# Two-layer decoder with attention, gated recurrence and a squared-ReLU MLP

A Trainium2 kernel in Tile, and a series of changes to it. Each change is traced through the code, then its result is given.

The kernel runs two layers over 1056 tokens in two halves of 512 and 544 columns, with activations and weights split into a high and a low F32R part so that three matmuls stand for one F32 product. A scheduler written in Python builds each engine operation as an `Op` with its dependencies, keeps a model clock, and emits ready operations by priority under `tc.manual_schedule(engines=ENGINES)`; `tensor` emits each matmul once the operations it waits for have been emitted. `fresh` treats tiles of one tag as a ring: a tile past the ring's size inherits the operations recorded so far on the tile that it replaces, and `slot` asks whether the oldest one is idle. The MLP's up projection forms seven products for each pair of row blocks (`WINO`), combines them in tiles `p1`, `U2` and `u11` to `u22`, and spills the sums to `ud`. `load_u` reads them back, applies the activation and splits the result for `down`, which adds into `xT`.

## The inputs

The reference program's inputs, by name, type and shape:

~~~text
x_prompt: float32 [1, 1024, 1024]
x_sample: float32 [8, 4, 1024]
cache_k: float32 [2, 8, 128, 2, 64]
cache_v: float32 [2, 8, 128, 2, 64]
state_hgrn: float32 [2, 8, 4, 128, 128]
attn_norm: float32 [2, 1024]
w_in: float32 [2, 1024, 2816]
att_sinks: float32 [2, 8]
hgrn_lower_bounds: float32 [2, 512]
hgrn_out_norm: float32 [2, 128]
w_o: float32 [2, 1024, 1024]
mlp_norm: float32 [2, 1024]
w_up: float32 [2, 1024, 4096]
w_down: float32 [2, 4096, 1024]
final_norm: float32 [1024]
~~~

## The kernel

This version passes the check below. Parts that the changes do not touch are left out, as marked.

~~~python
import itertools
from contextlib import ExitStack
import concourse.bass as bass
import concourse.tile as tile
from concourse import mybir
from concourse._compat import with_exitstack
F32 = mybir.dt.float32
F32R = mybir.dt.float32r
U8 = mybir.dt.uint8
AF = mybir.ActivationFunctionType
ALU = mybir.AluOpType
AX = mybir.AxisListType
PSUM = bass.MemoryType.PSUM
P = 128
D = 1024
KD = D // P
NP = 1024
NS = 32
T = NP + NS
DEPTH = 2
NB = 8
DFF = 4096
IN_W = 2816
EPS = 1e-6
NEG = -1e30
HALF = [(0, 512), (512, 544)]
CHUNK = [[(0, 512)], [(0, 272), (272, 272)]]
LATENCY = 0.0
STEP = 0.1
SLACK = 6.0
TSW = 1.5
URGENT = 6.0
LP = 2
AB = 2
HB = 2
AS = 0.0
HS = 0.0
LO = 0
PER = 1
KEY_E = 'V'
PRD_E = 'G'
QRY_E = 'V'
RAW = 3
E = mybir.EngineType
ENGINES = {E.PE, E.Activation, E.DVE, E.Pool, E.SP}
NPRE = 4
RP = 4
TAIL = [(0, (0, 512)), (1, (0, 352)), (1, (352, 192))]
LEVELS = [1, 2, 4, 8, 16, 32, 64]
SWAP = [*range(8, 16), *range(8), *range(16, 32)]
FG = 4
WINO = [("A11", "B11"), ("S3", "T3"), ("S2", "T2"), ("A12", "B21"), ("S1", "T1"), ("S4", "B22"), ("A22", "T4")]
MORD = [0, 4, 1, 5, 2, 6, 3, 7]
NG = DFF // (P * FG)
UNIT = KD * P
ORDER = [[('f', 0), ('h', 0), ('i', 0), ('k', 0), ('v', 0), ('q', 0), ('f', 1), ('g', 0), ('h', 1), ('i', 1), ('q', 1), ('g', 1), ('q', 2), ('f', 2), ('h', 2), ('i', 2), ('q', 3), ('g', 2), ('f', 3), ('h', 3), ('i', 3), ('g', 3)], [('k', 0), ('v', 0), ('i', 0), ('q', 0), ('f', 0), ('h', 0), ('g', 0), ('q', 1), ('f', 1), ('h', 1), ('q', 2), ('i', 1), ('g', 1), ('f', 2), ('q', 3), ('h', 2), ('g', 2), ('i', 2), ('f', 3), ('h', 3), ('g', 3), ('i', 3)]]
# ... lines 57 to 62 left out
):
    nc = tc.nc
    TE = nc.tensor
    clock, slack, port = [0.0], [0.0], [0.0]
    state, rings, engines, count = {}, {}, [], itertools.count()
    def key(x):
        n = x.tensor.name
        return (n, x.offset) if n.startswith(("xd", "mixd", "ud")) else n
    def extent(x):
        if x.tensor.name.startswith(("xd", "mixd", "ud")):
            return 0, 1, 0, 1
        (step, n), rest = x.ap[0], x.ap[1:]
        lo, p = x.offset % step, x.offset // step
        return lo, lo + 1 + sum((c - 1) * d for d, c in rest), p, p + n
    def conflicts(x, write):
        a = state[key(x)] = [e for e in state.get(key(x), []) if e[1].end is None or e[1].end > clock[0]]
        lo, hi, p, q = extent(x)
        return [op for (l, h, r, t), op, w in a if (write or w) and l < hi and lo < h and r < q and p < t]
    def access(x, write, op):
        state.setdefault(key(x), []).append((extent(x), op, write))
    def ended(ops):
        return all(op.end is not None and op.end <= clock[0] for op in ops)
    def fresh(t, ring, bufs):
        r = rings.setdefault(ring, [])
        r.append(key(t[:, 0:1]))
        if len(r) > bufs:
            state[r[-1]] = [((0, 1 << 30, 0, P), op, False) for _, op, _ in state.get(r.pop(0), [])]
        return t
    def slot(ring, bufs, n=1):
        r = rings.get(ring, [])
        return all(ended(e[1] for e in state.get(k, [])) for k in r[:max(n - bufs + len(r), 0)])
    def there(x):
        return ended(op for _, op, w in state.get(key(x), []) if w)
    class Op:
        def __init__(self, eng, ins, outs, emit, cost, after=(), port=False):
            self.eng, self.emit, self.cost, self.end, self.port = eng, emit, cost, None, port
            self.prio, self.est, self.left, self.wake = clock[0] + slack[0], clock[0], 0, []
            self.seq = next(count)
            for op in {op for x in ins for op in conflicts(x, False)} | {
                    op for x in list(outs) + list(after) for op in conflicts(x, True)}:
                if op.end is None:
                    op.wake.append(self)
                    self.left += 1
                else:
                    self.est = max(self.est, op.end)
            for x in ins:
                access(x, False, self)
            for x in outs:
                access(x, True, self)
            if not self.left:
                eng.ready.append(self)
        def start(self, t):
            if self.port:
                t = max(t, port[0])
            self.eng.at, self.end = self.eng.take(t, self.cost())
            if self.port:
# ... lines 119 to 121 left out
            for op in self.wake:
                op.est = max(op.est, self.end)
                op.left -= 1
                if not op.left:
                    op.eng.ready.append(op)
    def advance(t):
        while True:
            first, eng = min(((max(e.at, min(op.est for op in e.ready)), i) for i, e in enumerate(engines) if e.ready),
                             default=(1e9, None))
            if first > t:
                return first
            eng = engines[eng]
            min((op for op in eng.ready if op.est <= first), key=lambda op: (op.prio + eng.extra(op), op.seq)).start(first)
    def drain(keys=None):
        while any(e.ready for e in engines) and (keys is None or any(
                op.end is None for k in keys for _, op, _ in state.get(k, []))):
            advance(advance(clock[0]))
    class Pool:
        def __init__(self, name, side="left"):
            self.guard = tc.tile_pool(name=name, bufs=1, reuse_waits="tile", side=side)
            self.pool, self.keys, self.used = self.guard.__enter__(), [], False
        def tile(self, *args, **kw):
            t = self.pool.tile(*args, **kw)
            self.keys.append(key(t[:, 0:1]))
            return t
        def busy(self):
            return not all(ended(e[1] for e in state.get(k, [])) for k in self.keys)
        def close(self):
            drain(self.keys)
            self.guard.__exit__(None, None, None)
    class Engine:
        def __init__(self, eng, cost, latency):
            self.eng, self.cost, self.at, self.ready, self.latency = eng, cost, 0.0, [], latency + LATENCY
            engines.append(self)
        def take(self, t, d):
            return t + d, t + d + self.latency
        def extra(self, op):
            return 0.0
        def __getattr__(self, op):
            f = getattr(self.eng, op)
            def call(*args, **kw):
                outs = [x for x in (kw["out"] if "out" in kw else args[0], kw.get("accum_out")) if x is not None]
                ins = [x for k, x in kw.items() if k not in ("out", "accum_out") and hasattr(x, "tensor")]
                shared = self is G or self is V and op not in ALONE and not any(
                    x.tensor.name.startswith(PSUM_TILES) for x in ins + outs)
                o = Op(self, ins, outs, lambda: f(*args, **kw), lambda: self.cost(op, outs[0], kw), port=shared)
                o.func = kw.get("func")
            return call
    class Scalar(Engine):
        table = None
        def extra(self, op):
            return TSW if op.func in TABLES and op.func != self.table else 0.0
    class Queue(Engine):
        def take(self, t, d):
            return t + d, t + d + 2.1
    def cols(x):
        n = 1
        for d in x.shape[1:]:
            n *= d
        return n
    TABLES = (AF.Exp, AF.Sigmoid, AF.Sqrt)
    ALONE = ("reciprocal", "tensor_reduce", "stream_shuffle", "memset")
    PSUM_TILES = ("acc", "sps", "tps", "aops", "ssps", "stps", "sops", "kvs", "dg", "lv", "ktp", "ktsp", "kv", "so",
                  "hops", "otp", "osp", "onp", "ksp", "vtp", "vsp", "hvp", "hvsp", "ssp")
    def act_cost(op, out, kw):
        t = 0.1 + 0.83e-3 * cols(out) + (0.18 if "accum_out" in kw else 0.0)
        if kw["func"] in TABLES and kw["func"] != S.table:
            S.table = kw["func"]
            t += 1.28
        return t
    V = Engine(nc.vector, lambda op, out, kw: 0.06 + cols(out if op != "tensor_reduce" else kw["in_"]) * (
        6.3e-3 if op == "reciprocal" else 0.7e-3 if op in ("tensor_scalar", "tensor_copy") else 1.05e-3), 0.13)
    S = Scalar(nc.scalar, act_cost, 0.14)
    G = Engine(nc.gpsimd, lambda op, out, kw: 0.05 + cols(out) * (2.3e-3 if op == "tensor_tensor" else 1.37e-3), 0.08)
    DQ = Queue(nc.sync, None, 0.0)
    EN = dict(V=V, S=S, G=G)
    PE_ = EN[PRD_E]
    KE, QE = EN[KEY_E], EN[QRY_E]
    def dma(out, in_, after=()):
        own = lambda x: [x] if not x.tensor.name.startswith("o_") else []
        Op(DQ, own(in_), own(out), lambda: nc.sync.dma_start(out=out, in_=in_),
           lambda: 0.05 + cols(out) * out.shape[0] * 4 / 3.6e5, after).func = None
    const = ctx.enter_context(tc.tile_pool(name="const", bufs=1))
    wpool = ctx.enter_context(tc.tile_pool(name="wpool", bufs=2))
    act = ctx.enter_context(tc.tile_pool(name="act", bufs=16))
    psA = ctx.enter_context(tc.tile_pool(name="psA", bufs=2, space=PSUM))
    psM = ctx.enter_context(tc.tile_pool(name="psM", bufs=4, space=PSUM))
    dram = ctx.enter_context(tc.tile_pool(name="dram", bufs=1, space=bass.MemoryType.DRAM))
    ctx.enter_context(tc.manual_schedule(engines=ENGINES))
    def mx(name, own=False):
        tag, bufs = (name, 1) if own else ("mx", 4)
        return fresh(psM.tile([P, 512], F32, tag=tag, name=name, bufs=bufs), tag, bufs)
    def load_const(src, shape, name, dt=F32):
        t = const.tile(list(shape), dt, name=name)
        dma(out=t, in_=src)
        return t
    eps_t = const.tile([P, 1], F32, name="eps_t")
    V.memset(eps_t, EPS)
    qbd = const.tile([P, 2, 4, 2, 4, 4], F32, name="qbd")
    G.memset(qbd, 0.0)
    carry = const.tile([P, 4, P], F32, name="carry")
    ones_r = const.tile([P, P], F32R, name="ones_r")
# ... lines 224 to 226 left out
    rstd = [const.tile([P, n], F32, name=f"rstd{h}") for h, (_, n) in enumerate(HALF)]
    lmask = const.tile([P, 7 * 128], U8, name="lmask")
    slmask = const.tile([NS, 2, 16], U8, name="slmask")
    xd = [xt] + [dram.tile([KD, P, T], F32, name=f"xd{l}") for l in range(1, DEPTH)]
    mixd = [dram.tile([KD, P, T], F32, name=f"mixd{l}") for l in range(DEPTH)]
    ud = [dram.tile([DFF // P, P, T], F32, name=f"ud{l}") for l in range(DEPTH)]
    class Done:
        def __init__(self, end):
            self.end = end
    def tensor(t, out, ins, first, emit):
        wait = [op for x in ins for op in conflicts(x, False)] + (conflicts(out, True) if first else [])
        wait = [op for op in wait if not isinstance(op, Done)]
        while any(op.end is None for op in wait):
            advance(advance(clock[0]))
        clock[0] = max([op.end for op in wait] + [clock[0]]) + t
        advance(clock[0])
        emit()
# ... lines 244 to 247 left out
    def mm(out, lhsT, rhs, **kw):
        n, m = cols(rhs), out.shape[0]
        t = max(256, n) * 4.25e-4 + 0.0094 if rhs.dtype == F32R else max(
            0.224 * m / P, n * {64: 1.04e-3, 32: 0.58e-3}.get(m, 1.75e-3))
        tensor(t, out, [lhsT, rhs], kw["start"], lambda: TE.matmul(out, lhsT, rhs, **kw))
    def tp(out, in_, idn):
        tensor(0.11, out, [in_], True, lambda: TE.transpose(out, in_, idn))
    class Lane:
        def __init__(self, gens=(), banks=1, slack=0.0):
            self.q, self.done, self.need, self.banks, self.slack = list(gens), 0, [], banks, slack
        def add(self, gen):
            self.q.append(gen)
        def ready(self):
            return self.q and all(there(x) for x in self.need if x is not None) and slot("mx", 4, self.banks)
# ... lines 262 to 272 left out
    def spawn(gen):
        tasks.append(Lane([gen]))
        return tasks[-1]
# ... lines 276 to 291 left out
    def view(t, offset, *dims):
        a = t[:, 0:1]
        return bass.AP(a.tensor, a.offset + offset, [list(a.ap[0])] + [list(d) for d in dims])
    def split(src, name, tag, pool, shape, scale=None):
        hi = fresh(pool.tile(shape, F32R, tag=tag, name=name + "h"), tag, 16)
        lo = fresh(pool.tile(shape, F32R, tag=tag, name=name + "l"), tag, 16)
        sc = 1.0 if scale is None else scale
        S.activation(out=hi, in_=src, func=AF.Identity, scale=sc)
        V.scalar_tensor_tensor(
            out=lo, in0=src, scalar=sc, in1=hi.bitcast(F32), op0=ALU.mult, op1=ALU.subtract)
        return hi, lo
    class Weights:
        def __init__(self):
            self.src, self.raw, self.until, self.units, self.index, self.parts = [], [], [], [], {}, []
            self.last, self.s2 = 1 << 30, None
        def add(self, key, src, kt):
            self.index[key] = len(self.units)
            self.until.append(len(self.units))
            self.units.append((2, kt, [len(self.src)]))
            self.src.append(src)
        def add_pair(self, key, *srcs):
            n = len(self.units)
            for i, (piece, *_) in enumerate(WINO):
                self.index[(*key, i)] = n + i
                self.units.append((1, piece, [len(self.src), len(self.src) + 1]))
            self.until += [n + 5, n + 6]
            self.src += srcs
        def load(self, cut=1, then=()):
            raw = fresh(wpool.tile([P, UNIT], F32, tag="wraw", name="wraw", bufs=RAW), "wraw", RAW)
# ... lines 321 to 326 left out
        def may_load(self):
            i = len(self.raw)
            return i < len(self.src) and (i < RAW or self.until[i - RAW] < len(self.parts))
        def split(self, eng):
# ... lines 331 to 333 left out
            tiles = lambda: [fresh(wpool.tile([P, 512], F32R, tag=t, name=t, bufs=6), t, 6) for t in ("whi", "wlo")]
            def two(hi, lo, x):
                S.activation(out=hi, in_=x, func=AF.Copy)
                eng.tensor_tensor(out=lo, in0=x, in1=hi.bitcast(F32), op=ALU.subtract)
            if isinstance(kind, str):
# ... lines 339 to 343 left out
                elif kind == "S2":
                    self.s2 = fresh(wpool.tile([P, 512], F32, tag="ws", name="ws", bufs=1), "ws", 1)
# ... lines 346 to 360 left out
        def split_last(self):
            n = UNIT // FG
            while len(self.parts) < len(self.units):
# ... lines 364 to 367 left out
                for o in range(0, UNIT, 512):
                    hi, lo = (fresh(act.tile([P, 512], F32R, tag="A0", name="wl"), "A0", 16) for _ in range(2))
# ... lines 370 to 373 left out
        def reach(self, j, eng=V):
            while len(self.parts) <= min(j, self.last - 1, len(self.units) - 1):
                while len(self.raw) <= self.units[len(self.parts)][2][-1]:
                    self.load()
                self.split(eng)
        def get(self, key, b=0, room=6, oldest=None):
            j = self.index[key]
            i, n = j if oldest is None else oldest, 0
            while i < len(self.units) and n + self.units[i][0] <= room:
                n += self.units[i][0]
                i += 1
            self.reach(i - 1)
            while self.may_load():
                self.load()
            return [tuple(t[:, b * P:(b + 1) * P] for t in p) for p in self.parts[j]]
    wide = [False]
    def bank(own=True):
        return fresh(psA.tile([P, 512], F32, tag="acc", name="acc"), "acc", 2) if own else mx("acc")
    def part(acc, w, x, k, o=0, n=512):
        for i, (a, b) in enumerate(((0, 0), (0, 1), (1, 0))):
            mm(acc[:, :n], w[k][a], x[k][b][:, o:o + n], start=(k == 0 and i == 0),
               stop=(k == len(w) - 1 and i == 2))
    def product(acc, w, x, o=0, n=512):
        for k in range(len(w)):
            part(acc, w, x, k, o, n)
            if k % PER == PER - 1 and k < len(w) - 1:
                yield
    def dense(w, x, chunk, evac, need=None, acc=None):
        o, n = chunk
        if acc is None:
            while not slot("acc", 2) and not (wide[0] and slot("mx", 4)):
                yield
            acc = bank(slot("acc", 2))
            yield from product(acc, w, x, o, n)
        while need is not None and not rstd_ok[need]:
            yield
        slack[0] = -URGENT
        evac(acc[:, :n], o, n)
        slack[0] = 0.0
        yield
    rstd_ok = [False, False]
    def reciprocal(x):
        n = x.shape[-1]
        for o in range(0, n, n // RP):
            V.reciprocal(out=x[:, o:o + n // RP], in_=x[:, o:o + n // RP])
    class Norm:
        def __init__(self, pool, h, chunks=None, ring=None, direct=0, share=False):
            self.h, self.chunks, self.direct, self.share = h, chunks or CHUNK[h], direct, share
            self.o, self.n = self.chunks[0][0], sum(n for _, n in self.chunks)
            self.ring = ring or (lambda name, bufs, dt=F32: fresh(
                pool.tile([P, 544], dt, tag=name, name=name, bufs=bufs), name, bufs))
            self.ss = []
            rstd_ok[h] = False
        def add(self, k, x):
            x = x[:, self.o:self.o + self.n]
            new = k < 2 or k >= KD + 1 - self.direct
            sq = (self.ring("ss", 2) if k < 2 else self.ring("tmp", 3))[:, :self.n]
            if self.share and k % 2:
                G.tensor_tensor(out=sq, in0=x, in1=x, op=ALU.mult)
            else:
                S.activation(out=sq, in_=x, func=AF.Square)
            if new:
                self.ss.append(sq)
            else:
                (V if k % 2 or self.share else G).tensor_tensor(out=self.ss[k % 2], in0=self.ss[k % 2], in1=sq, op=ALU.add)
        def finish(self):
            ss, h = self.ss, self.h
            if not self.direct:
                V.tensor_tensor(out=ss[1], in0=ss[0], in1=ss[1], op=ALU.add)
                hi, lo = (self.ring("tmp", 3, F32R)[:, :self.n] for _ in range(2))
                S.activation(out=hi, in_=ss[1], func=AF.Copy)
                V.tensor_tensor(out=lo, in0=ss[1], in1=hi.bitcast(F32), op=ALU.subtract)
                ss = [hi, lo]
            yield ss
            for o, n in self.chunks:
                ps = mx("ssp")
                for i, t in enumerate(ss):
                    mm(ps[:, :n], ones if self.direct else ones_r, t[:, o - self.o:o - self.o + n], start=(i == 0), stop=(i == len(ss) - 1))
                S.activation(out=rstd[h][:, o:o + n], in_=ps[:, :n], func=AF.Sqrt, scale=1.0 / D, bias=eps_t)
                reciprocal(rstd[h][:, o:o + n])
            rstd_ok[h] = True
    def make_xg(xt, g, h, k):
        return split(xt[k][h], f"xg{h}", f"A{h}", act, [P, HALF[h][1]], scale=g[:, k:k + 1])
    poolR = Pool("init", "right")
    W = Weights()
# ... lines 459 to 472 left out
    def x_tiles(pool):
        return [[pool.tile([P, n], F32, name=f"xT{k}_{h}", tag=f"xT{k}_{h}") for h, (_, n) in enumerate(HALF)]
                for k in range(KD)]
    poolR.used = True
    xT0 = x_tiles(poolR)
    def load_x(k, h):
        base, n = HALF[h]
        dma(out=xT0[k][h], in_=xt[k, :, base:base + n])
# ... lines 481 to 491 left out
    lm_t = poolR.tile([P, 7 * 128], F32, name="lm_t", tag="lm_t")
# ... lines 493 to 506 left out
    slm_t = poolR.tile([NS, 2, 16], F32, name="slm_t", tag="slm_t")
# ... lines 508 to 510 left out
    nsink = const.tile([P, DEPTH, 4, 2], F32, name="nsink")
    V.tensor_scalar(out=nsink, in0=sink_t, scalar1=-1.0, scalar2=None, op0=ALU.mult)
    nsrow = const.tile([P, DEPTH], F32, name="nsrow")
    V.tensor_scalar(out=nsrow, in0=srow_t, scalar1=-1.0, scalar2=None, op0=ALU.mult)
    lb = const.tile([P, DEPTH, 4], F32, name="lb")
    om = const.tile([P, DEPTH, 4], F32, name="om")
    pe = const.tile([P, DEPTH, 4], F32, name="pe")
    pmx = const.tile([P, 4], F32, name="pmx")
# ... lines 519 to 568 left out
    def wait(need, gen):
        yield need
        yield from gen
    def mixer(l, xg, pre, before):
        poolH, poolA = Pool(f"hg{l}"), None
        att0, hg0 = att.done, hg.done
        def tile_of(pool):
            def t(tag, bufs=1, shape=None, name=None, dt=F32):
                return fresh(pool().tile(shape or [P, 544], dt, tag=tag, name=name or tag, bufs=bufs), tag, bufs)
            return t
# ... lines 579 to 584 left out
        def split_mix(k, h, t):
            n = HALF[h][1]
            mixhl[h][k] = split(t[:, :n], f"mx{h}", f"A{h}", act, [P, n])
        samples = []
        def load_mix(k, h):
            base, n = HALF[h]
            t = tH("mixH", 2, name="mixL")
            dma(out=t[:, :n], in_=mixd[l][k, :, base:base + n], after=samples if h == 1 and k < 4 else ())
            split_mix(k, h, t)
        def spill_mix(k, h, t, n):
            base = HALF[h][0]
            dma(out=mixd[l][k, :, base:base + n], in_=t[:, :n])
        def stored(k, h):
            if free[h]:
                load_mix(k, h)
            else:
                spilled[h].append(k)
        def put_mix(k, h, t):
            if free[h]:
                split_mix(k, h, t)
            else:
                spill_mix(k, h, t, HALF[h][1])
                spilled[h].append(k)
        def set_free(h):
            free[h] = True
            for k in spilled[h]:
                load_mix(k, h)
# ... lines 612 to 922 left out
        for h in range(2):
# ... lines 924 to 937 left out
            def k_work(z, h=h):
# ... lines 939 to 951 left out
                if h == 1:
# ... lines 953 to 959 left out
                    S.activation(out=ktp, in_=ps[:, 2 * P:3 * P], func=AF.Copy)
                    dma(out=nkp[l], in_=ktp)
                    new_cache(nks, ck, kts)
            def new_cache(dst, src, new):
                dma(out=dst[l, :, 0:124, :], in_=src[l, :, 4:128, :])
                for b in range(NB):
                    dma(out=dst[l, b, 124:128, :], in_=new[4 * b:4 * b + 4, :])
            def v_work(z, h=h):
                yield [z]
                vt = tA("vt", 2, [P, 4, P])
                ps = mx("vtp")
                for c in range(4):
                    tp(ps[:, c * P:(c + 1) * P], z[:, c * P:(c + 1) * P], ident)
                S.activation(out=vt, in_=ps.rearrange("p (c e) -> p c e", c=4), func=AF.Copy)
                kv[h] = vt
                if h == 1:
                    vs = tA("vs", 1, [NS, P])
                    ps = mx("vsp")
                    tp(ps[:NS, 0:P], z[:, 512:544], ident)
                    S.activation(out=vs, in_=ps[:NS, 0:P], func=AF.Copy)
                    kv["vs"] = vs
                    dma(out=nvp[l], in_=vt[:, 3, :])
                    new_cache(nvs, cv, vs)
            def hv_work(z, s, h=h):
# ... lines 984 to 986 left out
                for c in range(4):
                    tp(ps[:, c * P:(c + 1) * P], z[:, c * P:(c + 1) * P], ident)
                S.activation(out=hv, in_=ps.rearrange("p (c e) -> p c e", c=4), func=AF.Copy)
                if h == 1:
                    zrep = z[:, 0:P]
# ... lines 992 to 996 left out
                    tp(ps[:, 0:P], zrep, ident)
                    S.activation(out=hvs, in_=ps[:NS, 0:P], func=AF.Copy)
                    S.activation(out=vst, in_=ps[:, 0:P], func=AF.Copy)
                    V.tensor_tensor(out=vst[64:128], in0=ps[64:128, 0:P], in1=vst[64:128].bitcast(F32),
                                    op=ALU.subtract)
                    s["hvs"], s["vst"] = hvs, vst
                s["hv"] = hv
            heads, zuse = [{} for _ in range(4)], []
            for i, (kind, m) in enumerate(ORDER[h]):
# ... lines 1006 to 1013 left out
                if poolA is None and kind in "kvq":
                    while before.used or (l and before.busy()):
                        yield
                    before.close()
# ... lines 1018 to 1020 left out
                def ev(ps, o, w):
                    V.tensor_tensor(out=z[:, o:o + w], in0=ps, in1=rstd[h][:, o:o + w], op=ALU.mult)
                w = W.get((l, h, kind, m))
                for chunk in CHUNK[h]:
# ... lines 1025 to 1033 left out
                elif kind == "q":
# ... lines 1035 to 1038 left out
                    for j in range(2):
                        r, ro = slice(j * 64, j * 64 + 64), slice(64 - j * 64, 128 - j * 64)
                        S.activation(out=q[r, j, :], in_=qt[r, :512], func=AF.Copy)
                        V.tensor_tensor(out=q[ro, j, :], in0=qt[r, :512], in1=q[r, j, :].bitcast(F32),
                                        op=ALU.subtract)
                        if h == 1:
                            V.tensor_copy(
                                out=qbd[r, :, :, j, m, :].rearrange("p g b t -> p (g b) t"),
                                in_=qt[r, 512:544].rearrange("p (b t) -> p b t", t=4))
                    def chain(h=h, m=m, q=q):
                        while ("k", h) not in kv or h not in kv:
                            yield
                        yield [q, kst, kv[h]]
                        yield from attention(h, m, q)
                        if h == 1 and m == 3:
                            yield from sample_attention()
# ... lines 1055 to 1067 left out
                    def chain(h=h, m=m, s=s):
                        yield [s["q"], s["k"]]
                        yield from hgrn(h, m, s)
# ... lines 1071 to 1080 left out
        def finish_att():
            while att.done - att0 < 8:
                yield
            poolA.close()
        def finish_hg():
            while hg.done - hg0 < 8 or states[-1].q:
                yield
            poolH.close()
        def half1_done():
            while None in mixhl[0]:
                yield
        return finish_att, finish_hg, half1_done, mixhl
    def main():
        xg, pre, before = [[], []], [], poolR
        for l in range(DEPTH):
# ... lines 1096 to 1098 left out
            while len(pre) < 2 and att.done < 8 * l + 8:
                while not slot("acc", 2):
                    yield
                pre.append(bank())
                yield from product(pre[-1], W.get((l, 0, "o", MORD[len(pre) - 1])), mixhl[0])
                yield
# ... lines 1105 to 1107 left out
            ldt = lambda: fresh(poolX.tile([P, 544], F32, tag="tmp", name="xl", bufs=1), "xl", 1)
            wide[0] = False
            xg2 = []
            def o_proj(h):
                base, n = HALF[h]
                norm, got = Norm(poolU, h, ring=uring) if h else None, []
                def late():
                    while not rstd_ok[0]:
                        yield
                    for m in range(KD):
                        while len(got) <= m:
                            yield
                        norm.add(m, got[m])
                    yield from norm.finish()
                if h:
                    spawn(late())
                for m in MORD:
                    w = W.get((l, h, "o", m))
                    xl = ldt()
                    dma(out=xl[:, :n], in_=xd[l][m, :, base:base + n])
                    def ev(ps, o, w_):
                        V.tensor_tensor(out=xT[m][h][:, o:o + w_], in0=ps, in1=xl[:, o:o + w_], op=ALU.add)
                    for chunk in CHUNK[h]:
                        yield from dense(w, mixhl[h], chunk, ev, None, pre.pop(0) if pre else None)
                    got.append(xT[m][h])
                    if h and m >= 4:
                        sums(1, m - 4)
                if h:
                    more_sums(1)
            wino = [{}, {}]
            tsum = {}
            def slots(h, names, tag, bufs, pool):
                n = HALF[h][1]
                for t in names:
                    wino[h][t] = [fresh(pool.tile([P, n], F32R, tag=f"{tag}{h}", name=f"x{h}{t}", bufs=bufs), f"{tag}{h}", bufs)
                                  for _ in range(4)]
            def operand(h, t):
                c = HALF[h][1] // 2
                return [(x[:, 0:c], x[:, c:2 * c]) for x in wino[h][t]]
            def two(h, t, k, src, scale=None):
                hi, lo = operand(h, t)[k]
                if scale is None:
                    S.activation(out=hi, in_=src, func=AF.Copy)
                    V.tensor_tensor(out=lo, in0=src, in1=hi.bitcast(F32), op=ALU.subtract)
                else:
                    S.activation(out=hi, in_=src, func=AF.Identity, scale=scale)
                    V.scalar_tensor_tensor(out=lo, in0=src, scalar=scale, in1=hi.bitcast(F32), op0=ALU.mult, op1=ALU.subtract)
            def gain(k):
                return mn_t[:, l, k:k + 1]
            def quarters(h, k):
                c = HALF[h][1] // 2
                return [xT[j][h][:, o:o + c] for j in (k, k + 4) for o in (0, c)]
            def sums(h, k):
                if not k:
                    slots(h, ("B11", "T3", "T2"), "B", 12, poolU)
                c = HALF[h][1] // 2
                x11, x12, x21, x22 = quarters(h, k)
                two(h, "B11", k, x11, gain(k))
                if k % 2 == 0:
                    tsum[h] = fresh(poolU.tile([P, 544], F32, tag="ts", name="ts", bufs=3), "ts", 3)
                t1 = tsum[h, k] = tsum[h][:, k % 2 * 272:k % 2 * 272 + c]
                V.tensor_tensor(out=t1, in0=x12, in1=x11, op=ALU.subtract)
                S.activation(out=t1, in_=t1, func=AF.Identity, scale=gain(k))
                b12 = utile("p1")[:, :c]
                S.activation(out=b12, in_=x12, func=AF.Identity, scale=gain(k))
                for t, y, f in (("T3", b12, b12), ("T2", t1, utile("U2")[:, :c])):
                    V.scalar_tensor_tensor(out=f, in0=x22, scalar=gain(k + 4), in1=y, op0=ALU.mult, op1=ALU.subtract)
                    two(h, t, k, f)
            def more_sums(h):
                slots(h, ("B21", "T1", "B22", "T4"), "A", 16, act)
                for k in range(4):
                    two(h, "B21", k, quarters(h, k)[2], gain(k + 4))
                for k in range(4):
                    two(h, "T1", k, tsum[h, k])
                for k in range(4):
                    two(h, "B22", k, quarters(h, k)[3], gain(k + 4))
                for k in range(4):
                    _, _, x21, x22 = quarters(h, k)
                    f = ldt()[:, :x21.shape[-1]]
                    V.tensor_tensor(out=f, in0=x21, in1=x22, op=ALU.subtract)
                    V.scalar_tensor_tensor(out=f, in0=f, scalar=gain(k + 4), in1=tsum[h, k], op0=ALU.mult, op1=ALU.add)
                    two(h, "T4", k, f)
            def utile(t, dt=F32):
                return fresh(poolU.tile([P, 544], dt, tag=t, name=t, bufs=1), t, 1)
            turn = dict(ss=itertools.cycle(("u12", "u22")), tmp=itertools.cycle(("u11", "u21")))
            def uring(name, bufs, dt=F32):
                return utile(next(turn[name]), dt)
            yield from o_proj(0)
            yield from finish_hg()
            poolU = Pool(f"mlp{l}")
            norm = Norm(poolU, 0, ring=uring)
            for k in range(4):
                sums(0, k)
                for m in (k, k + 4):
                    norm.add(2 * k + (m > k), xT[m][0])
            spawn(norm.finish())
            more_sums(0)
            yield from o_proj(1)
            us = {}
            def load_u(f):
                tag, bufs, pool = ("A", 16, act) if (f + 8) % 14 < 8 else ("B", 12, poolU)
                us[f] = []
                slack[0] = SLACK
                for h, (base, n) in enumerate(HALF):
                    hi, lo = (fresh(pool.tile([P, n], F32R, tag=f"{tag}{h}", name=f"u{p}", bufs=bufs), f"{tag}{h}", bufs)
                              for p in "hl")
                    r = fresh(poolU.tile([P, 544], F32, tag="ts", name="ur", bufs=3), "ts", 3)[:, :n]
                    dma(out=r, in_=ud[l][f, :, base:base + n], after=[ud[l][f, :, base + n // 2:base + n]])
                    V.scalar_tensor_tensor(out=r, in0=r, scalar=0.0, in1=rstd[h], op0=ALU.max, op1=ALU.mult)
                    S.activation(out=r, in_=r, func=AF.Square)
                    S.activation(out=hi, in_=r, func=AF.Copy)
                    V.tensor_tensor(out=lo, in0=r, in1=hi.bitcast(F32), op=ALU.subtract)
                    us[f].append((hi, lo))
                slack[0] = 0.0
            def up():
                pairs = NG * FG // 2
                steps = [(0, h, i) for h, i in [(0, i) for i in range(6)] + [(1, 0), (1, 1), (1, 2), (0, 6)] + [
                    (1, i) for i in range(3, 7)]]
                steps += [(p, h, i) for p in range(1, pairs) for i in range(7) for h in range(2)]
                units = [W.index[l, "up", p, i] for p, _, i in steps]
                banks, tiles = {}, {}
                for n, (p, h, i) in enumerate(steps):
                    base, width = HALF[h]
                    c = width // 2
                    w, x = W.get((l, "up", p, i), oldest=min(units[n:n + 20])), operand(h, WINO[i][1])
                    own = "hops" if h else "aops"
                    while not (slot(own, 1) if i == 1 else slot("acc", 2) or slot("mx", 4)):
                        yield
                    acc = mx(own, 1) if i == 1 else bank(slot("acc", 2))
                    acc = banks[h, i] = acc[:, :c]
                    for k in range(4):
                        part(acc, w, x, k, 0, c)
                        if k < 3:
                            yield
                    def tile_(t):
                        if (p, t) not in tiles:
                            tiles[p, t] = utile(t)
                        return tiles[p, t][:, 272 * h:272 * h + c]
                    def add(t, ps, y):
                        V.tensor_tensor(out=tile_(t), in0=ps, in1=tile_(y), op=ALU.add)
                    def put(t):
                        o = (int(t[2]) - 1) * c
                        dma(out=ud[l][2 * p + int(t[1]) - 1, :, base + o:base + o + c], in_=tile_(t))
                    while i >= 2 and not rstd_ok[1]:
                        yield
                    slack[0] = -URGENT
                    if i == 0:
                        S.activation(out=tile_("p1"), in_=acc, func=AF.Copy)
                    elif i == 2:
                        add("U2", acc, "p1")
                        add("u21", banks[h, 1], "U2")
                    elif i == 3:
                        add("u11", acc, "p1")
                        put("u11")
                    elif i == 4:
                        add("u12", acc, "U2")
                        add("u22", acc, "u21")
                        put("u22")
                    elif i == 5:
                        add("u12", acc, "u12")
                        put("u12")
                    elif i == 6:
                        add("u21", acc, "u21")
                        put("u21")
                    slack[0] = 0.0
                    if p == pairs - 1 and h == 1 and i < 3:
                        load_u(2 * i)
                        load_u(2 * i + 1)
                    yield
            def down(g):
# ... lines 1278 to 1288 left out
                for rep, m, (h, chunk) in order:
                    base, n = HALF[h]
                    w = W.get((l, "down", g, rep, m // 2), m % 2)
                    def ev(ps, o, w_):
                        V.tensor_tensor(out=xT[m][h][:, o:o + w_], in0=xT[m][h][:, o:o + w_], in1=ps, op=ALU.add)
                    yield from dense(w, [u[h] for u in xu], chunk, ev)
                    if last:
                        after(h, chunk, m)
            norms = {}
            def after(h, chunk, m):
                o, n = chunk
                c = slice(o, o + n)
                if l < DEPTH - 1:
                    if o + n < HALF[h][1]:
                        return
                    if m == 0:
                        norms[h] = Norm(poolU, h, ring=uring)
                        xg[h] = []
                    xg[h].append(make_xg(xT, an_t[:, l + 1], h, m))
                    norms[h].add(m, xT[m][h])
                    base, n = HALF[h]
                    dma(out=xd[l + 1][m, :, base:base + n], in_=xT[m][h])
                    if m == KD - 1:
                        spawn(norms[h].finish())
                    return
                i = TAIL.index((h, chunk))
                if m == 0:
                    norms[i] = Norm(poolU, h, [chunk], direct=3 if i == 2 else 0, ring=uring if i < 2 else (
                        lambda name, bufs: fresh(act.tile([P, 544], F32, tag="A1", name=name), "A1", 16)))
                norms[i].add(m, xT[m][h])
                def fin(norm):
                    yield from norm.finish()
                    slack[0] = 4.0 if i < 2 else 0.0
                    t0, per = HALF[h][0] + o, 544 // n
                    for k0 in range(0, KD, per):
                        ks = range(k0, min(k0 + per, KD))
                        y = fresh(act.tile([P, 544], F32, tag="A1", name="y"), "A1", 16)
                        for j, k in enumerate(ks):
                            yk = y[:, j * n:(j + 1) * n]
                            if k % 3 == 1:
                                G.tensor_tensor(out=yk, in0=xT[k][h][:, c], in1=rstd[h][:, c], op=ALU.mult)
                            else:
                                V.scalar_tensor_tensor(out=yk, in0=xT[k][h][:, c], scalar=fn_t[:, k:k + 1],
                                                       in1=rstd[h][:, c], op0=ALU.mult, op1=ALU.mult)
                        dma(out=yt[k0:ks[-1] + 1, :, t0:t0 + n].rearrange("k p t -> p k t"),
                            in_=y[:, 0:len(ks) * n].rearrange("p (k t) -> p k t", t=n))
                    slack[0] = 0.0
                if m % 3 == 1:
                    S.activation(out=xT[m][h][:, c], in_=xT[m][h][:, c], func=AF.Identity, scale=fn_t[:, m:m + 1])
# ... lines 1338 to 1344 left out
            if l < DEPTH - 1:
                pre, before = [bank()], poolX
                yield from product(pre[0], W.get((l + 1, 0, *ORDER[0][0])), xg[0])
                yield
            while tasks or poolU.busy():
                yield
            poolU.close()
        poolX.close()
    run(main())
    drain()
def _order():
    import numpy as np
    p = np.arange(1024).reshape(2, 4, 128)
    return np.concatenate([p[:, :2], p[:, 2:, ::-1]], axis=1).reshape(-1)
def _constants():
# ... lines 1360 to 1362 left out
    c = np.arange(128)[None, :]
    own, rev = np.where(c <= r, 0.0, NEG), np.where(c >= r, 0.0, NEG)
    nr, rn = np.where(c + r >= 127, 0.0, NEG), np.where(c + r <= 127, 0.0, NEG)
    amask = np.concatenate([rn, own, nr, rev, own, rev], axis=1).astype(f)
    row_b, row_t = r // 32, r % 4
    new = np.arange(32)[None, :]
# ... lines 1369 to 1396 left out
def kernel(**inputs):
# ... lines 1398 to 1409 left out
    rows = [64 * hd + i for m in range(4) for hd in (m, m + 4) for i in range(64)] + list(range(512, 1024))
    blocks = lambda w, n: w.reshape(w.shape[0], -1, 128, w.shape[2] // n, n).transpose(0, 3, 2, 1, 4).reshape(
        w.shape[0], w.shape[2] // n, 128, -1)
    ck = a["cache_k"].reshape(2, 8, 128, 128)
    per_part = lambda w: w.reshape(w.shape[0], -1, 128).transpose(2, 0, 1)
    heads = np.array([[m, m + 4] for m in range(4)])
    row_head = np.array([4 * j + m for _ in range(4) for j in range(2) for m in range(4) for _ in range(4)])
# ... lines 1417 to 1434 left out
    args = [nc.dram_tensor(k, v.shape, mybir.dt.from_np(v.dtype), kind="ExternalInput").ap()
            for k, v in arrays.items()]
    args += [nc.dram_tensor("o_" + k, s, F32, kind="ExternalOutput").ap() for k, s in outs]
# ... lines 1438 to 1450 left out
~~~

## The check

Each version is built for the chip and then run in the instruction-level simulator with its race detector on. The run must end, and the outputs must be finite and agree with the reference within bounds. A version can fail by a data race (a PSUM bank conflict among them), a semaphore race, a deadlock, NaN or inf, wrong values, a read of memory that it has not written, or a refusal by the build. The simulator fills memory that was never written with NaN and refuses most reads of bytes that still belong to an earlier tile. Tile gives a tile its slot at its first write; tiles of one tag take their slots in the order in which the code first writes them, while other ready work may be reordered; a deadlock over slots is found when the kernel is built.

## Change 1, to the kernel above

~~~diff
--- before.py
+++ after.py
@@ -30,6 +30,7 @@
 SLACK = 6.0
 TSW = 1.5
 URGENT = 6.0
+SUMS = 20.0
 LP = 2
 AB = 2
 HB = 2
@@ -1197,11 +1198,15 @@
             poolU = Pool(f"mlp{l}")
             norm = Norm(poolU, 0, ring=uring)
             for k in range(4):
+                slack[0] = SUMS
                 sums(0, k)
+                slack[0] = 0.0
                 for m in (k, k + 4):
                     norm.add(2 * k + (m > k), xT[m][0])
             spawn(norm.finish())
+            slack[0] = SUMS
             more_sums(0)
+            slack[0] = 0.0
             yield from o_proj(1)
             us = {}
             def load_u(f):
~~~

The change adds `SUMS = 20.0` and sets `slack[0]` to it around `sums(0, k)` and `more_sums(0)`, so their engine operations get later priorities. Two things are to be checked: whether tiles of each shared ring, such as `xl`, `ts` and `A0`, are still first written in the order `fresh` assumes, and whether every reader of the operand tiles still waits for the postponed writes.

`fresh` gives a tile past its ring's size every operation recorded on the tile it replaces, and `Op.__init__` keeps a write out of `eng.ready` until those have started. `xl` has one slot: `more_sums(0)` draws four tiles, then `o_proj(1)` draws its own, and the first `dma(out=xl[:, :n], ...)` inherits the last `T4` scratch's operations. `ts` has three: `sums(0, ...)` and `sums(1, ...)` draw two each, and the fourth inherits readers that `more_sums(0)` has already created. The sixteen `A0` operand tiles replace sixteen `mixhl[0]` tiles, whose matmuls were emitted by the end of `o_proj(0)`. `SUMS` enters only `prio`, which chooses among ready operations.

An operand write is entered by `access(x, True, self)` at creation, whatever its priority. `mm` hands `[lhsT, rhs]` to `tensor`, which finds these writes through `conflicts(x, False)` and calls `advance` while any has `op.end is None`.

Neither `sums` nor `more_sums` yields, so the slack reaches no other operation. `u11` to `u22` stay behind `while i >= 2 and not rstd_ok[1]`. Each of these orders is still enforced by a dependency or a wait.

Verdict: it passes the check.

Result: the version passed the check.

## Change 2, to the kernel above

~~~diff
--- before.py
+++ after.py
@@ -1230,11 +1230,9 @@
                     base, width = HALF[h]
                     c = width // 2
                     w, x = W.get((l, "up", p, i), oldest=min(units[n:n + 20])), operand(h, WINO[i][1])
-                    own = "hops" if h else "aops"
-                    while not (slot(own, 1) if i == 1 else slot("acc", 2) or slot("mx", 4)):
+                    while not slot("acc", 2) and not slot("mx", 4):
                         yield
-                    acc = mx(own, 1) if i == 1 else bank(slot("acc", 2))
-                    acc = banks[h, i] = acc[:, :c]
+                    acc = banks[h, i] = bank(slot("acc", 2))[:, :c]
                     for k in range(4):
                         part(acc, w, x, k, 0, c)
                         if k < 3:
@@ -1248,8 +1246,6 @@
                     def put(t):
                         o = (int(t[2]) - 1) * c
                         dma(out=ud[l][2 * p + int(t[1]) - 1, :, base + o:base + o + c], in_=tile_(t))
-                    while i >= 2 and not rstd_ok[1]:
-                        yield
                     slack[0] = -URGENT
                     if i == 0:
                         S.activation(out=tile_("p1"), in_=acc, func=AF.Copy)
~~~

The change takes all accumulators in `up` from the `acc` and `mx` rings, dropping the `aops` and `hops` banks, and removes the wait on `rstd_ok[1]`. Two things are to be checked: whether `banks[h, 1]` keeps its slot until `add("u21", ...)` reads it, and whether half 1's `Norm` has finished with its `uring` tiles before `up` takes tags `u11` to `u22`.

The reader of `banks[h, 1]` is created only in step `i == 2`. In pair 0 a half's steps 0, 1, 2 run in a row, so step 2 replaces step 0 in the two-slot `acc` ring. From pair 1 the halves alternate, and `slot("acc", 2)` can call an unread `banks[0, 1]` free. That is a fault, but pair 0 comes first.

Half 1's `Norm` alternates `tmp` between `u11` and `u21`: six squares, then `hi` on `u11` and `lo` on `u21`. `finish` yields `ss` before the matmuls that read `lo`. The write of `lo` competes with 30 older V operations of `sums(1, 3)` and `more_sums(1)`, about 0.35 each, while three products of 12 matmuls at 0.118 bring `up` to step 2 in 4.3.

So `add("u21", banks[h, 1], "U2")` draws `u21` with those matmuls unrecorded, waits, of the replaced tile's operations, only for the write of `lo`, and is emitted ahead of them. The single slot stays with `lo` until they have read it. Under `tc.manual_schedule(engines=ENGINES)` each engine keeps its own emitted order, so the add needs a release from matmuls that likely stand on PE behind products waiting for V operations placed behind the add.

Verdict: it deadlocks.

Result: the version deadlocked.

~~~text
DeadlockException: Deadlock detected!
Tile u21_6297 (needed by I-6339, InstTensorTensor from kernel.py::167) is waiting for a slot of tag 'u21' (without tag= or offset=, a tile's tag is its name) of pool 'mlp0' (bufs=1); all of that tag's slots are held by u21_6236.
If the tiles on a line above must be live at the same time, raise bufs= for their tag or give some of them another tag.
  line 1434, in kernel: with tile.TileContext(nc) as tc:
~~~

## Change 3, on top of change 1

~~~diff
--- before.py
+++ after.py
@@ -1132,9 +1132,13 @@
                         yield from dense(w, mixhl[h], chunk, ev, None, pre.pop(0) if pre else None)
                     got.append(xT[m][h])
                     if h and m >= 4:
+                        slack[0] = SUMS / 2
                         sums(1, m - 4)
+                        slack[0] = 0.0
                 if h:
+                    slack[0] = 0
                     more_sums(1)
+                    slack[0] = 0.0
             wino = [{}, {}]
             tsum = {}
             def slots(h, names, tag, bufs, pool):
@@ -1184,7 +1188,7 @@
                     two(h, "B22", k, quarters(h, k)[3], gain(k + 4))
                 for k in range(4):
                     _, _, x21, x22 = quarters(h, k)
-                    f = ldt()[:, :x21.shape[-1]]
+                    f = (ldt() if h else utile("U2"))[:, :x21.shape[-1]]
                     V.tensor_tensor(out=f, in0=x21, in1=x22, op=ALU.subtract)
                     V.scalar_tensor_tensor(out=f, in0=f, scalar=gain(k + 4), in1=tsum[h, k], op0=ALU.mult, op1=ALU.add)
                     two(h, "T4", k, f)
@@ -1235,11 +1239,9 @@
                     base, width = HALF[h]
                     c = width // 2
                     w, x = W.get((l, "up", p, i), oldest=min(units[n:n + 20])), operand(h, WINO[i][1])
-                    own = "hops" if h else "aops"
-                    while not (slot(own, 1) if i == 1 else slot("acc", 2) or slot("mx", 4)):
+                    while not slot("acc", 2) and not slot("mx", 4):
                         yield
-                    acc = mx(own, 1) if i == 1 else bank(slot("acc", 2))
-                    acc = banks[h, i] = acc[:, :c]
+                    acc = banks[h, i] = bank(slot("acc", 2))[:, :c]
                     for k in range(4):
                         part(acc, w, x, k, 0, c)
                         if k < 3:
~~~

The change sets slack around `sums(1, ...)` and `more_sums(1)`, moves half 0's `T4` scratch from `xl` to `U2`, and takes all `up` accumulators from the `acc` and `mx` rings. Two things are to be checked: whether `banks[h, 1]` keeps its slot until `add("u21", ...)` reads it, and whether each `U2` tile's last read precedes the next first write across `more_sums(0)`, `sums(1, ...)` and `up`.

The only reader of `banks[h, 1]`, `add("u21", banks[h, 1], "U2")`, is created at the end of step `i == 2`. `slot("acc", 2)` calls the older of two `acc` tiles free once its recorded operations have ended. In pair 0 a half's steps 0, 1, 2 run in a row, so step 2 replaces step 0. From pair 1 the steps, as (h, i), run (0, 0), (1, 0), (0, 1), (1, 1), (0, 2). The first two are emptied into `p1` in under 0.5, within one product of about 1.4, so `banks[0, 1]` and `banks[1, 1]` take both `acc` slots. At (0, 2) nothing is pending on `banks[0, 1]`, and `bank` draws a third `acc` tile.

Its first matmul waits for a slot. `banks[0, 1]` waits for `add("u21", ...)`, which reads `U2`, which `add("U2", acc, "p1")` makes from the waiting product. `banks[1, 1]` needs product (1, 2), later on PE, where matmuls keep program order. The circle is closed.

`U2` itself holds: each draw passes through `fresh` with one buffer, after the previous tile's users were created.

Verdict: it deadlocks.

Result: the version deadlocked.

~~~text
DeadlockException: Deadlock detected!
Tile acc_6621 (needed by I-6623, InstMatmult from kernel.py::253) is waiting for a slot of tag 'acc' (without tag= or offset=, a tile's tag is its name) of pool 'psA' (bufs=2); all of that tag's slots are held by acc_6589, acc_6605.
If the tiles on a line above must be live at the same time, raise bufs= for their tag or give some of them another tag.
  line 1445, in kernel: with tile.TileContext(nc) as tc:
~~~

## Change 4, to the kernel above

~~~diff
--- before.py
+++ after.py
@@ -1183,7 +1183,7 @@
                     two(h, "B22", k, quarters(h, k)[3], gain(k + 4))
                 for k in range(4):
                     _, _, x21, x22 = quarters(h, k)
-                    f = ldt()[:, :x21.shape[-1]]
+                    f = (ldt() if h else utile("U2"))[:, :x21.shape[-1]]
                     V.tensor_tensor(out=f, in0=x21, in1=x22, op=ALU.subtract)
                     V.scalar_tensor_tensor(out=f, in0=f, scalar=gain(k + 4), in1=tsum[h, k], op0=ALU.mult, op1=ALU.add)
                     two(h, "T4", k, f)
@@ -1230,11 +1230,9 @@
                     base, width = HALF[h]
                     c = width // 2
                     w, x = W.get((l, "up", p, i), oldest=min(units[n:n + 20])), operand(h, WINO[i][1])
-                    own = "hops" if h else "aops"
-                    while not (slot(own, 1) if i == 1 else slot("acc", 2) or slot("mx", 4)):
+                    while not slot("acc", 2) and not slot("mx", 4):
                         yield
-                    acc = mx(own, 1) if i == 1 else bank(slot("acc", 2))
-                    acc = banks[h, i] = acc[:, :c]
+                    acc = banks[h, i] = bank(slot("acc", 2))[:, :c]
                     for k in range(4):
                         part(acc, w, x, k, 0, c)
                         if k < 3:
~~~

The change moves half 0's `T4` scratch in `more_sums` from `xl` to `U2`, and takes every accumulator in `up` from the `acc` and `mx` rings instead of separate `aops` and `hops` banks. Two things are to be checked: whether successive users of the single `U2` slot follow one another without overlap, and whether no later product claims the slot of `banks[h, 1]` before `add("u21", ...)` reads it.

`utile("U2")` calls `fresh` with one buffer, so each new tile's first write inherits all operations recorded on the last one. `sums(0, k)` draws four, `more_sums(0)` four for `T4`, `sums(1, k)` four; each call creates the tile's writes and the reads in `two` before the next draw. `up` draws one per pair, read in steps 2 and 4 of both halves, before the next pair's step 2. `U2` users follow one another.

`acc` has two slots. From pair 1 of 16, `steps` alternates halves: products 1 of half 0 and half 1, then product 2 of half 0. The two products 0 before them leave `acc` quickly through `S.activation(out=tile_("p1"), ...)`, so `banks[0, 1]` and `banks[1, 1]` fill both slots. Neither has a reader yet, since `add("u21", banks[h, 1], "U2")` is created after product 2. `slot("acc", 2)` sees no pending operation, and product 2 of half 0 draws a third tile.

That product waits for a slot; `banks[0, 1]` waits for its add; the add waits for `U2`, which needs that product. `banks[1, 1]` waits for half 1's product 2, behind it on PE, where the Trainium skill's "PSUM — Partial Sum Buffer" has matmuls start in program order.

Verdict: it deadlocks.

Result: the version deadlocked.

~~~text
DeadlockException: Deadlock detected!
Tile acc_6621 (needed by I-6623, InstMatmult from kernel.py::252) is waiting for a slot of tag 'acc' (without tag= or offset=, a tile's tag is its name) of pool 'psA' (bufs=2); all of that tag's slots are held by acc_6589, acc_6605.
If the tiles on a line above must be live at the same time, raise bufs= for their tag or give some of them another tag.
  line 1436, in kernel: with tile.TileContext(nc) as tc:
~~~
